# A change to a kernel

A Trainium2 kernel in raw Bass. Each change is traced through the code before it is run; then its result is given, and at the end why.

## The inputs

From the reference program:

~~~python
D_MODEL = 1024
BATCH = 1
SEQ = 256
DEPTH = 2
CHUNK = 64
N_MIXERS = 2
N_A = (DEPTH + 1) // 2
N_B = DEPTH // 2
NORM_EPS = 1e-6
MLA_HEADS = 8
QK_NOPE = 128
QK_ROPE = 64
QK_HEAD = QK_NOPE + QK_ROPE
V_HEAD = 128
Q_LORA = 384
KV_LORA = 256
ROPE_BASE = 10000.0
Q_BLOCK = 128
LRU_WIDTH = D_MODEL
LRU_HEADS = 8
LRU_BLOCK = LRU_WIDTH // LRU_HEADS
CONV_WIDTH = 4
LRU_C = 8.0
DENSE_FF = 2816
N_EXPERTS = 8
TOP_K = 2
EXPERT_FF = 3584
MAX_POS_OFFSET = 8192
kernel_name = "hybrid_mla_rglru_moe_stream_encoder"
~~~

The reference program's inputs, by name, type and shape:

~~~text
x: float32 [1, 256, 1024]
positions: int32 [1, 256]
norm_mix: float32 [2, 1024]
norm_ffn: float32 [2, 1024]
mla_w_in: float32 [1, 1024, 704]
mla_g_qa: float32 [1, 384]
mla_w_qb: float32 [1, 384, 1536]
mla_g_kva: float32 [1, 256]
mla_w_kvb: float32 [1, 256, 2048]
mla_g_qn: float32 [1, 192]
mla_g_kn: float32 [1, 192]
mla_w_o: float32 [1, 1024, 1024]
lru_w_in: float32 [1, 1024, 2048]
lru_b_in: float32 [1, 2048]
lru_conv_w: float32 [1, 4, 1024]
lru_conv_b: float32 [1, 1024]
lru_w_gate_a: float32 [1, 8, 128, 128]
lru_b_gate_a: float32 [1, 8, 128]
lru_w_gate_i: float32 [1, 8, 128, 128]
lru_b_gate_i: float32 [1, 8, 128]
lru_lambda: float32 [1, 1024]
lru_w_out: float32 [1, 1024, 1024]
lru_b_out: float32 [1, 1024]
ffn_w1: float32 [1, 1024, 2816]
ffn_w3: float32 [1, 1024, 2816]
ffn_w2: float32 [1, 2816, 1024]
moe_w_router: float32 [1, 1024, 8]
moe_b_router: float32 [1, 8]
moe_w1: float32 [1, 8, 1024, 3584]
moe_w3: float32 [1, 8, 1024, 3584]
moe_w2: float32 [1, 8, 3584, 1024]
~~~

## The kernel

This version passes the check below. Parts that the changes do not touch are left out, as marked.

~~~python
from contextlib import ExitStack
import numpy as np
import concourse.bass as bass
from concourse import mybir
ALU = mybir.AluOpType
ACT = mybir.ActivationFunctionType
AX = mybir.AxisListType
F32 = mybir.dt.float32
F32R = mybir.dt.float32r
I32 = mybir.dt.int32
U32 = mybir.dt.uint32
P = 128
BANK = 512
SBUF_BASE, SBUF_END = 16512, 229344
NORM_EPS = 1e-6
ROPE_BASE = 10000.0
UNIT = 2048
RAW_SLOTS = 14
# ... lines 19 to 22 left out
GROUP = 2
NEG = -1.0e30
MISS = 1000.0
NOWHERE = 512
# ... lines 27 to 33 left out
        self.nc, self.base, self.at, self.end = nc, base, base, base + size
    def take(self, name, shape, dtype=F32):
        size = 4 * int(np.prod(shape[1:]))
        tensor = self.nc.alloc_sbuf_tensor_at(name, shape, dtype, offset=self.at)
        self.at += (size + 31) // 32 * 32
        assert self.at <= self.end, (name, self.at, self.end)
        return tensor
# ... lines 41 to 45 left out
class Chain:
    def __init__(self, engine, sem):
        self.engine, self.sem, self.count = engine, sem, 0
# ... lines 49 to 51 left out
    def settle(self):
        self.engine.wait_ge(self.sem, self.count)
# ... lines 54 to 56 left out
def encoder_trunk(nc, x, positions, norm_mix, norm_ffn, mla_w_in, mla_g_qa, mla_w_qb, mla_g_kva,
# ... lines 58 to 61 left out
    _, SEQ, D = x.shape
    TT = SEQ // P
    KD = D // P
    Q_LORA, KV_LORA = mla_g_qa.shape[1], mla_g_kva.shape[1]
    QK_HEAD = mla_g_qn.shape[1]
    HEADS = mla_w_qb.shape[2] // QK_HEAD
# ... lines 68 to 75 left out
    LRU_HEADS, E = lru_w_gate_a.shape[1], moe_w1.shape[1]
# ... lines 77 to 110 left out
    MCOLS = [(c, min(CHUNK, EFF - c)) for c in range(0, EFF, CHUNK)]
    MSTEPS = len(MCOLS)
# ... lines 113 to 115 left out
    M_W1, M_W3, M_W2 = {}, {}, {}
# ... lines 117 to 130 left out
    N_BODY = len(body_units)
    UPS = [KD // (UNIT // w) for c0, w in MCOLS]
# ... lines 133 to 135 left out
    OCC = N_BODY // RAW_SLOTS
# ... lines 137 to 144 left out
    landed_at, count = [], [0] * RAW_SLOTS
# ... lines 146 to 151 left out
    slot_count = list(count)
    sbuf = Region(nc, SBUF_BASE, SBUF_END - SBUF_BASE)
    res = sbuf.take("residual", [P, TT, D])
    act_hi = sbuf.take("act_hi", [P, KD * SEQ], F32R)
    act_lo = sbuf.take("act_lo", [P, KD * SEQ], F32R)
    mid = sbuf.skip(18432)
    raw_region = sbuf.skip(RAW_SLOTS * UNIT * 4)
    hi_region = sbuf.skip(HI_SLOTS * UNIT * 4)
    w_hi = [Region(nc, hi_region.base + (i - N_PRE) % HI_SLOTS * UNIT * 4, UNIT * 4).take(f"w_hi{i}", [P, UNIT], F32R)
            for i in range(HI_SLOTS)]
    raw = [Region(nc, raw_region.base + i * UNIT * 4, UNIT * 4).take(f"w_raw{i}", [P, UNIT])
           for i in range(RAW_SLOTS)]
    w_lo = [Region(nc, raw_region.base + i * UNIT * 4, UNIT * 4).take(f"w_lo{i}", [P, UNIT], F32R)
            for i in range(RAW_SLOTS)]
    ident = sbuf.take("ident", [P, P])
    rows = sbuf.take("vector_rows", [P, P])
    lam = [sbuf.take(f"lam{i}", [P, LRU_HEADS]) for i in range(6)]
    cols = sbuf.take("vector_cols", [P, P])
    ones = sbuf.take("ones", [P, P])
    before = sbuf.take("before", [P, P])
    slot_ids = sbuf.take("slot_ids", [P, 2 * P])
    expert_ids = sbuf.take("expert_ids", [P, E])
    w_router = sbuf.take("w_router", [P, KD, E])
    b_router = sbuf.take("b_router", [P, E])
    sumsq = sbuf.take("sumsq", [P, 8])
    rstd = sbuf.take("rstd", [P, 8])
    minus_half = sbuf.take("minus_half", [P, 16])
    rank = sbuf.take("rank", [P, TT, E])
    gates = sbuf.take("gates", [P, TT, E, 2])
# ... lines 181 to 188 stand in the diff
    m = over(mid.base, 18432)
    trig = [m.take(f"trig{i}", [P, TT, HALF]) for i in range(4)]
    m = over(mid.base + 8192, 18432 - 8192)
    xn = m.take("x_normed", [P, TT, D])
    m = over(mid.base, 18432)
# ... lines 194 to 196 left out
    junk = over(mid.base + 8192, 8192).take("squares", [P, UNIT])
    m = over(mid.base, 18432)
    f_h = [m.take(f"ffn_h{i}", [P, BANK]) for i in range(2)]
    f_hi = m.take("ffn_h_hi", [P, BANK], F32R)
    f_lo = m.take("ffn_h_lo", [P, BANK], F32R)
    m = over(mid.base, 18432)
# ... lines 203 to 205 left out
    homes = [m.at] + [raw_region.base + slot_of(N_PRE - RAW_SLOTS + s) * UNIT * 4 for s in range(KEPT)]
# ... lines 207 to 214 left out
    m = over(mid.base, 18432)
    rx = m.take("router_x", [P, TT, D])
# ... lines 217 to 219 left out
    m = over(mid.base, 18432)
    e_h = m.take("expert_h", [P, CHUNK])
    hT_hi = m.take("expert_hT_hi", [P, CHUNK], F32R)
    hT_lo = m.take("expert_hT_lo", [P, CHUNK], F32R)
    m = over(hi_region.base + MOE_AHEAD * UNIT * 4, (HI_SLOTS - MOE_AHEAD) * UNIT * 4)
# ... lines 225 to 230 stand in the diff
    hcat_at = far.at
    hcat = far.take("hcat", [P, TT, CAT])
    lat_at = far.at
    lat_hi = far.take("latent_hi", [P, LAT, SEQ], F32R)
    lat_lo = far.take("latent_lo", [P, LAT, SEQ], F32R)
# ... lines 236 to 238 left out
    qT_at = far.at
# ... lines 240 to 245 left out
    pos_i = far.take("pos_i", [P, TT], I32)
# ... lines 247 to 260 left out
    R_MIX, R_FFN, R_QA, R_KVA, R_QN, R_KN, R_BIN, R_CW, R_CB, R_BA, R_BI, R_LAM, R_BO, R_GR = (
        0, 16, 32, 35, 37, 38, 39, 55, 87, 95, 103, 111, 119, 127)
    vectors = [
# ... lines 264 to 267 left out
        (R_QN, mla_g_qn[:, 0:NOPE]), (R_KN, mla_g_kn[:, 0:NOPE]),
        (R_BIN, lru_b_in.rearrange("l (k p) -> (l k) p", p=P)),
        (R_CW, lru_conv_w[0].rearrange("j (k p) -> (j k) p", p=P)),
        (R_CB, lru_conv_b.rearrange("l (k p) -> (l k) p", p=P)),
        (R_BA, lru_b_gate_a[0]), (R_BI, lru_b_gate_i[0]),
# ... lines 273 to 278 stand in the diff
        def sem(name):
            return ctx.enter_context(nc.semaphore(name))
        raw_landed = [sem(f"raw_landed{i}") for i in range(RAW_SLOTS)]
        hi_ready = sem("hi_ready")
        lo_ready = sem("lo_ready")
# ... lines 284 to 321 left out
        gain_rows, rx_ready, rx_turned, rxT_ready = (
            sem("gain_rows"), sem("rx_ready"), sem("rx_turned"), sem("rxT_ready"))
        tok_hi_ready, tok_lo_ready = sem("tok_hi_ready"), sem("tok_lo_ready")
        logits_ready, top_ready, top_exp, mask_ready, ranks_ready, routed = (
            sem("logits_ready"), sem("top_ready"), sem("top_exp"), sem("mask_ready"),
            sem("ranks_ready"), sem("routed"))
        sel_ready, gathered, slots_picked = sem("sel_ready"), sem("gathered"), sem("slots_picked")
        in_hi_ready, in_lo_ready = sem("in_hi_ready"), sem("in_lo_ready")
        gate_col_ready, token_ready = sem("gate_col_ready"), sem("token_ready")
# ... lines 331 to 336 stand in the diff
        block = ctx.enter_context(nc.Block())
        def experts(engine, body, prologue=None, last=None, extra=None):
            if prologue:
                prologue()
            for p in range(E // GROUP - 1 if last else E // GROUP):
                body(p * GROUP, p * GROUP, 0)
            if last:
                last(E - GROUP, E - GROUP, 0)
            engine.wait_ge(keys_sorted, 1)
            done = engine.alloc_register(f"passes_{engine.engine.name}")
            engine.reg_mov(done, E)
            with engine.Fori(0, OVERFLOWS) as r:
                key = engine.value_load(top_keys[0:1, bass.ds(r, 1)], min_val=0, max_val=SEQ * E + E - 1)
                with engine.If(key > P * E + E - 1):
                    e = engine.value_load(top_experts[0:1, bass.ds(r, 1)], min_val=0, max_val=E - 1)
                    (extra or body)(engine.snap(done, min_val=E, max_val=2 * E), e, P)
                    engine.reg_add(done, done, 1)
            return engine.snap(done, min_val=E, max_val=2 * E)
        def column(e):
# ... lines 356 to 369 stand in the diff
            return g % HI_SLOTS if g < N_PRE else (N_PRE + (g - N_PRE) % MOE_AHEAD) % HI_SLOTS
        @block.sync
        def _(sp):
            sp.dma_start(rows[0:R_FFN, :], vectors[0][1]).then_inc(mix_landed, 16)
            for i in range(TT):
                sp.dma_start(res[:, i, :], x[0, i * P:(i + 1) * P, :]).then_inc(x_landed, 16)
            for g, parts in enumerate(units):
# ... lines 377 to 379 left out
                elif g <= N_ATT + FAR_SLOTS:
# ... lines 381 to 387 left out
            def one_pass(base, d, e):
                one = slice(e, e + 1) if isinstance(e, int) else bass.ds(e, 1)
                w1, w3, w2 = (w[0, one] for w in (moe_w1, moe_w3, moe_w2))
                for u, (name, k0, n, c0, w) in enumerate(body_units):
                    src = {"w1": w1, "w3": w3, "w2": w2}[name][:, k0 * P:(k0 + n) * P, c0:c0 + w]
                    slot = slot_of(N_PRE + u)
                    dst = raw[slot][:, :].rearrange("p (k n) -> p k n", k=n)
                    if isinstance(base, int) and base + d * N_BODY + u < RAW_SLOTS:
                        sp.wait_ge(unit_used, min(N_PRE + u - RAW_SLOTS + KEPT + 1, N_PRE))
                    else:
                        sp.wait_ge(unit_used, base + (d * N_BODY + N_PRE + u - RAW_SLOTS + 1))
                    sp.dma_start(dst, src.rearrange("o (k p) n -> p (o k) n", p=P)).then_inc(raw_landed[slot], 16)
            def body(n, e, off):
                base = held(sp, n * N_BODY)
                for d in range(GROUP):
                    one_pass(base, d, e + d)
            def extra(n, e, off):
# ... lines 405 to 407 left out
        def _(pool):
            own = Chain(pool, pool_own)
            def power(dst, src, n, scale, bias, done):
                own.link(pool.tensor_scalar(dst, src, scale, bias, ALU.mult, ALU.add))
                pool.tensor_tensor(dst, dst, minus_half[:, 0:n], ALU.pow).then_inc(done, 1)
# ... lines 413 to 418 left out
            pool.affine_select(out=ident[:], in_=ident[:], compare_op=ALU.not_equal, fill=1.0,
                               base=0, pattern=[[-1, P]], channel_multiplier=1).then_inc(const_ready, 1)
# ... lines 421 to 436 left out
            own.step(pool.affine_select(out=before[:], in_=before[:], compare_op=ALU.is_gt, fill=0.0,
                                        base=0, pattern=[[1, P]], channel_multiplier=-1))
            own.step(pool.memset(mask[0:P // 2, P // 2:P], NEG))
            own.step(pool.iota(slot_ids[:], pattern=[[1, 2 * P]], base=0, channel_multiplier=0,
                               allow_small_or_imprecise_dtypes=True))
            own.step(pool.iota(expert_ids[:], pattern=[[1, E]], base=0, channel_multiplier=0,
                               allow_small_or_imprecise_dtypes=True))
            own.step(pool.memset(qrT[:], 0.0))
            own.step(pool.iota(gates[:, :, :, 1], pattern=[[P, TT], [0, E]], base=-NOWHERE, channel_multiplier=1,
# ... lines 446 to 457 left out
            own.settle()
            power(rsh[:, 0, :], ssh[:, 0, :], 16, 1.0 / QK_HEAD, NORM_EPS, head_rstd)
            pool.wait_ge(head_sq_act, 16)
            pool.wait_ge(head_sq, TT + 16)
# ... lines 462 to 487 stand in the diff
        def _(pe):
            def product(dst, a, b, start, stop):
                pe.matmul(dst, a[0], b[0], start=start, stop=False)
                pe.matmul(dst, a[0], b[1], start=False, stop=False)
# ... lines 492 to 505 left out
            pe.transpose(ps[:, 0, 0:R_FFN], rows[0:R_FFN, :], ident[0:R_FFN, 0:R_FFN]).then_inc(rows_turned, 1)
# ... lines 507 to 689 left out
            def lru_gates(s, done, count):
# ... lines 691 to 699 left out
                ins.then_inc(done, count)
# ... lines 701 to 739 left out
            for b in range(KD // 2):
                for kk in range(2):
                    for i in range(TT):
                        ins = pe.transpose(ps[:, b, kk * SEQ + i * P:kk * SEQ + (i + 1) * P],
                                           res[:, i, (2 * b + kk) * P:(2 * b + kk + 1) * P], ident[:])
                ins.then_inc(rx_turned, 1)
            pe.wait_ge(w_gained, KD)
            for i in range(TT):
                for k in range(KD):
                    pe.wait_ge(rxT_ready, k // 2 + 1)
                    ins = pe.matmul(ps[:, 6, i * E:(i + 1) * E], rxT[:, k, i * P:(i + 1) * P], w_router[:, k, :],
                                    start=k == 0, stop=k == KD - 1)
            ins.then_inc(logits_ready, 1)
            chosen = rsm[6]
            pe.wait_ge(mask_ready, 1)
            pe.matmul(ps[:, 7, 0:E], before[:], chosen[:, 0, :], start=True, stop=True)
            pe.matmul(ps[:, 7, E:2 * E], ones[:], chosen[:, 0, :], start=True, stop=False)
            pe.matmul(ps[:, 7, E:2 * E], before[:], chosen[:, 1, :], start=False, stop=True)
# ... lines 758 to 765 stand in the diff
                        for i in range(TT):
                            ins = pe.matmul(ps[:, k // per, k % per * GROUP * P:(k % per + 1) * GROUP * P],
                                            src[:, i * D + k * P:i * D + (k + 1) * P], sel[:, i, :],
                                            start=j == 0 and i == 0, stop=j == 1 and i == TT - 1)
# ... lines 770 to 800 stand in the diff
                            a = (in_hi[:, kk, col:col + P], in_lo[:, kk, col:col + P])
                            for b in range(w // BANK):
# ... lines 803 to 810 stand in the diff
                def down(t):
                    if t == 0 and not (isinstance(n, int) and n + d == 0):
                        pe.wait_ge(out_ready, h_base + h0)
                    for j in range(DOWNS[t]):
                        u = M_W2[t, j]
                        split(u)
                        pe.wait_ge(hT_lo_ready, v_base + (v0 + 2 * t + j // 2 + 1))
                        for k in range(2):
                            c = 2 * j + k
                            for b in range(2):
                                ins = product(ps[:, 4 + b, :], (hT_hi[:, c * P:(c + 1) * P], hT_lo[:, c * P:(c + 1) * P]),
                                              cols_of(N_PRE + u, k * D + b * BANK, BANK),
                                              t == 0 and c == 0, t == MSTEPS - 1 and c == 3)
# ... lines 824 to 833 stand in the diff
                    up(M_W1, t, 0)
                    up(M_W3, t, 2)
                    if t:
# ... lines 837 to 850 stand in the diff
            def hi(g):
                assert g == split[0], (g, split)
                split[0] += 1
                act.wait_ge(raw_landed[slot_of(g)], landed_at[g])
                if g >= HI_SLOTS:
                    act.wait_ge(unit_used, g - HI_SLOTS + 1)
                act.activation(w_hi[hi_slot(g)][:, 0:width[g]], raw[slot_of(g)][:, 0:width[g]],
                               ACT.Copy).then_inc(hi_ready, 1)
# ... lines 859 to 864 left out
            def norm_apply(i):
                act.wait_ge(rstd_ready, i + 1)
                act.activation(xn[:, 0, :], res[:, 0, :], ACT.Copy, scale=rstd[:, 0:1]).then_inc(xn0_ready, 1)
            def norm_hi(i, gain):
                for k in range(KD):
                    act.wait_ge(xn_turned, 4 * i + k // 2 + 1)
                    act.activation(act_hi[:, k * SEQ:(k + 1) * SEQ], ps[:, 4 + k // 2, k % 2 * SEQ:(k % 2 + 1) * SEQ],
                                   ACT.Copy, scale=cols[:, gain + k:gain + k + 1]).then_inc(act_hi_ready, 1)
# ... lines 873 to 878 left out
            for i in range(TT):
                act.wait_ge(rstd_ready, 1)
                for c in range(2):
                    w = CAT // 2
                    act.activation(hcat[:, i, c * w:(c + 1) * w], ps[:, 2 * i + c, 0:w], ACT.Copy,
                                   scale=rstd[:, i:i + 1]).then_inc(cat_ready, 1)
            hi(6)
            act.wait_ge(cols_ready, 3)
            for c in range(LAT):
                act.wait_ge(lat_turned, min(c // 2 * 2 + 2, LAT))
                act.activation(lat_hi[:, c, :], ps[:, 4 + c // 2, c % 2 * SEQ:(c % 2 + 1) * SEQ], ACT.Copy,
                               scale=cols[:, R_QA + c:R_QA + c + 1]).then_inc(lat_hi_ready, 1)
# ... lines 891 to 900 left out
            def copy_kv(j):
                act.wait_ge(unit_used, U_KV[j] + 1)
                for c in range(2):
                    src = ps[:, 4 * j + c, :].rearrange("p (h d) -> p h d", h=2)
                    h = 4 * j + 2 * c
                    act.activation(kn[:, 0, h:h + 2, :], src[:, :, 0:NOPE], ACT.Copy,
                                   scale=rstd[:, 4:5]).then_inc(kv0_copied, 1)
                    act.activation(vt[:, 0, h:h + 2, :], src[:, :, NOPE:], ACT.Copy,
                                   scale=rstd[:, 4:5]).then_inc(kv0_copied, 1)
# ... lines 910 to 920 left out
            for j in range(3):
                hi(9 + j)
                act.wait_ge(unit_used, U_Q[j] + 1)
                for i in range(TT):
                    q_flat = qn[:, i, :, :].rearrange("p h d -> p (h d)")
                    act.activation(q_flat[:, j * BANK:(j + 1) * BANK], ps[:, 2 * j + i, :], ACT.Copy,
                                   scale=rstd[:, 2 + i:3 + i]).then_inc(q_copied, 1)
            act.wait_ge(head_rstd, 1)
            for h in range(HEADS):
                act.activation(kn[:, 0, h, :], kn[:, 0, h, :], ACT.Copy, scale=rsh[:, 0, h:h + 1]).then_inc(kn0_scaled, 1)
# ... lines 931 to 933 left out
            for b in range(0, 12, 2):
# ... lines 935 to 937 left out
                if b < 4:
                    act.activation(qT[:, 2 * b:2 * b + 2, :], src, ACT.Copy,
                                   scale=cols[:, R_QN:R_QN + 1]).then_inc(kqT_act, 1)
                elif b < 8:
                    act.activation(kT[:, 2 * (b - 4):2 * (b - 4) + 2, :], src, ACT.Copy,
                                   scale=cols[:, R_KN:R_KN + 1]).then_inc(kqT_act, 1)
                elif b < 10:
                    act.activation(krT[:, 2 * (b - 8):2 * (b - 8) + 2, :], src, ACT.Copy).then_inc(kqT_act, 1)
                else:
                    h = 4 * (b - 10)
                    act.activation(qrT[0:ROPE, h:h + 4:2, :], src[0:ROPE], ACT.Copy).then_inc(kqT_act, 1)
                    act.activation(qrT[ROPE:P, h + 1:h + 4:2, :], src[ROPE:P], ACT.Copy).then_inc(kqT_act, 1)
            def exps(h):
# ... lines 951 to 953 left out
                for i in range(TT):
                    at = slice(i * P, i * P + (i + 1) * P)
                    act.activation(pr[h % 4][:, at], ps[:, h % 4, at], ACT.Exp, bias=smax[:, h, i:i + 1],
                                   scale=rsh[:, 1, i * HEADS + h:i * HEADS + h + 1],
                                   accum_out=ssum[:, h, i:i + 1]).then_inc(exp_ready, 1)
            def probs_T(h):
# ... lines 960 to 962 left out
                act.activation(prT[h % 2][:], ps[:, 4 + h % 2, 0:3 * P], ACT.Copy).then_inc(probsT_ready, 1)
            def head_hi(h):
                act.wait_ge(pv_ready, h + 1)
                act.activation(act_hi[:, h * SEQ:(h + 1) * SEQ], ps[:, 6 + h % 2, 0:SEQ],
                               ACT.Copy).then_inc(o_hi_ready, 1)
# ... lines 968 to 984 left out
            def f_split(s):
                act.wait_ge(f_h_ready, s + 1)
                act.activation(f_hi[:], f_h[s % 2][:], ACT.Copy).then_inc(f_hi_ready, 1)
# ... lines 988 to 1010 left out
            def conv_hi(s):
                act.wait_ge(conv_ready, 2 * (s + 1))
                act.activation(lc_hi[:], xc[s][:], ACT.Copy).then_inc(xc_hi_ready, 1)
# ... lines 1014 to 1027 left out
            def exps_of(s):
                for c in range(2):
                    h = 2 * s + c
                    act.activation(ra[s][:, c, :], ra[s][:, c, :], ACT.Exp, scale=decay[:, 1, h:h + 1]).then_inc(at_ready, 1)
# ... lines 1032 to 1040 left out
            def out_hi(s):
                act.wait_ge(y_ready, s + 1)
                act.activation(ly_hi[s][:], iu[s][:], ACT.Copy).then_inc(y_hi_ready, 1)
# ... lines 1044 to 1081 left out
            for b in range(KD // 2):
                act.wait_ge(rx_turned, b + 1)
                act.activation(rxT[:, 2 * b:2 * b + 2, :], ps[:, b, :].rearrange("p (k t) -> p k t", k=2),
                               ACT.Copy).then_inc(rxT_ready, 1)
            for i in range(TT):
                act.wait_ge(rx_ready, 2 * (i + 1))
                act.activation(act_hi[:, i * D:(i + 1) * D], rx[:, i, :], ACT.Copy).then_inc(tok_hi_ready, 1)
# ... lines 1089 to 1103 stand in the diff
                    act.wait_ge(raw_landed[slot], l_base + landed)
                    act.wait_ge(unit_used, u_base + (u0 + u - MOE_AHEAD + 1))
                    act.activation(w_hi[hi_slot(N_PRE + u)][:], raw[slot][:], ACT.Copy).then_inc(hi_ready, 1)
                def silu(t):
                    w = MCOLS[t][1]
                    act.wait_ge(unit_used, u_base + (u0 + M_W1[t, UPS[t] - 1] + 1))
                    act.activation(e_h[:, 0:w], ps[:, 0:w // BANK, :].rearrange("p b n -> p (b n)"),
                                   ACT.Silu).then_inc(silu_ready, 1)
                def turned(t):
                    for b in range(MCOLS[t][1] // BANK):
                        act.wait_ge(h_turned, v_base + (v0 + 2 * t + b + 1))
# ... lines 1115 to 1140 stand in the diff
                act.wait_ge(unit_used, u_base + (u0 + N_BODY))
                act.wait_ge(gate_col_ready, n + (d + 1))
                if not (isinstance(n, int) and n + d == 0):
# ... lines 1144 to 1161 stand in the diff
            split = [0]
            def lo(g):
                assert g == split[0], (g, split)
                split[0] += 1
                dve.wait_ge(hi_ready, g + 1)
                s, h, w = slot_of(g), hi_slot(g), width[g]
                dve.tensor_tensor(w_lo[s][:, 0:w], raw[s][:, 0:w], w_hi[h][:, 0:w].bitcast(F32),
                                  ALU.subtract).then_inc(lo_ready, 1)
# ... lines 1170 to 1179 left out
            def norm_lo(i, gain):
                for k in range(KD):
                    dve.wait_ge(act_hi_ready, KD * i + k // 2 * 2 + 2)
                    at = slice(k * SEQ, (k + 1) * SEQ)
                    dve.scalar_tensor_tensor(out=act_lo[:, at], in0=ps[:, 4 + k // 2, k % 2 * SEQ:(k % 2 + 1) * SEQ],
                                             scalar=cols[:, gain + k:gain + k + 1], in1=act_hi[:, at].bitcast(F32),
                                             op0=ALU.mult, op1=ALU.subtract).then_inc(act_lo_ready, 1)
# ... lines 1187 to 1213 left out
            for c in range(LAT):
                dve.wait_ge(lat_hi_ready, min(c // 2 * 2 + 2, LAT))
                dve.scalar_tensor_tensor(out=lat_lo[:, c, :], in0=ps[:, 4 + c // 2, c % 2 * SEQ:(c % 2 + 1) * SEQ],
                                         scalar=cols[:, R_QA + c:R_QA + c + 1], in1=lat_hi[:, c, :].bitcast(F32),
                                         op0=ALU.mult, op1=ALU.subtract).then_inc(lat_lo_ready, 1)
# ... lines 1219 to 1228 left out
            def rope(x1, x2, o1, o2, shape, done=None):
# ... lines 1230 to 1235 left out
                for ins in (dve.tensor_tensor(o1, t[0], t[1], ALU.subtract),
                            dve.tensor_tensor(o2, t[2], t[3], ALU.add)):
                    ins.then_inc(done, 1) if done else own.step(ins)
# ... lines 1239 to 1311 left out
            def normalise(h):
                dve.wait_ge(exp_ready, 2 * h + 2)
                own.link(dve.reciprocal(sinv[:, h, :], ssum[:, h, :]))
                for i in range(TT):
                    at = slice(i * P, i * P + (i + 1) * P)
                    dve.tensor_scalar(pr[h % 4][:, at], pr[h % 4][:, at], sinv[:, h, i:i + 1], None,
                                      ALU.mult).then_inc(probs_ready, 1)
            def head_lo(h):
                dve.wait_ge(o_hi_ready, h + 1)
                at = slice(h * SEQ, (h + 1) * SEQ)
                dve.tensor_tensor(act_lo[:, at], ps[:, 6 + h % 2, 0:SEQ], act_hi[:, at].bitcast(F32),
                                  ALU.subtract).then_inc(o_lo_ready, 1)
# ... lines 1324 to 1331 left out
            def add_residual(last_unit, n):
                for i in range(TT):
                    for c in range(2):
# ... lines 1335 to 1338 left out
                        at = slice(c * BANK, (c + 1) * BANK)
                        dve.tensor_tensor(res[:, i, at], res[:, i, at], ps[:, 2 * i + c, :], ALU.add).then_inc(res_ready, 1)
# ... lines 1341 to 1347 left out
            def f_mult(s):
# ... lines 1349 to 1354 left out
                dve.tensor_tensor(f_lo[:], f_h[s % 2][:], f_hi[:].bitcast(F32), ALU.subtract).then_inc(f_lo_ready, 1)
# ... lines 1356 to 1410 left out
            def conv_lo(s):
                dve.wait_ge(xc_hi_ready, s + 1)
                dve.tensor_tensor(lc_lo[:], xc[s][:], lc_hi[:].bitcast(F32), ALU.subtract).then_inc(xc_lo_ready, 1)
# ... lines 1414 to 1431 left out
            def out_lo(s):
                dve.wait_ge(y_hi_ready, s + 1)
                dve.tensor_tensor(ly_lo[s][:], iu[s][:], ly_hi[s][:].bitcast(F32), ALU.subtract).then_inc(y_lo_ready, 1)
# ... lines 1435 to 1475 left out
            for i in range(TT):
                for c in range(2):
                    at = slice(c * BANK, (c + 1) * BANK)
                    dve.scalar_tensor_tensor(out=rx[:, i, at], in0=res[:, i, at], scalar=rstd[:, i:i + 1],
                                             in1=ps[:, 4 + c, :], op0=ALU.mult, op1=ALU.mult).then_inc(rx_ready, 1)
            for i in range(TT):
                dve.wait_ge(tok_hi_ready, i + 1)
                at = slice(i * D, (i + 1) * D)
                dve.tensor_tensor(act_lo[:, at], rx[:, i, :], act_hi[:, at].bitcast(F32),
                                  ALU.subtract).then_inc(tok_lo_ready, 1)
            logits, top, diff, ediff, first, second, chosen, weight, idx_f, tmp = rsm
# ... lines 1487 to 1497 left out
            dve.tensor_tensor(diff[:, :, 0:1], top[:, :, 1:2], top[:, :, 0:1], ALU.subtract).then_inc(top_ready, 1)
# ... lines 1499 to 1501 left out
            own.step(dve.tensor_tensor(first[:], ids, idx_f[:, :, 0:1].to_broadcast(shape), ALU.is_equal))
            own.link(dve.tensor_tensor(second[:], ids, idx_f[:, :, 1:2].to_broadcast(shape), ALU.is_equal))
            dve.tensor_tensor(chosen[:], first[:], second[:], ALU.add).then_inc(mask_ready, 1)
# ... lines 1505 to 1508 left out
            own.step(dve.tensor_tensor(first[:], first[:], weight[:, :, 0:1].to_broadcast(shape), ALU.mult))
            own.link(dve.tensor_tensor(second[:], second[:], weight[:, :, 1:2].to_broadcast(shape), ALU.mult))
            own.step(dve.tensor_tensor(gates[:, :, :, 0], first[:], second[:], ALU.add))
            dve.wait_ge(ranks_ready, 1)
            own.link(dve.tensor_scalar(tmp[:], ps[:, 7, 0:TT * E].rearrange("p (i e) -> p i e", e=E), MISS, None, ALU.add))
# ... lines 1514 to 1516 left out
            dve.wait_ge(tok_lo_ready, 2)
            dve.scalar_tensor_tensor(out=keys[:], in0=ps[:, 7, 2 * E:3 * E], scalar=float(E), in1=expert_ids[:],
                                     op0=ALU.mult, op1=ALU.add).then_inc(routed, 1)
            def select(e, c, off):
# ... lines 1521 to 1536 stand in the diff
                    dve.tensor_tensor(w_lo[s][:], raw[s][:], w_hi[h][:].bitcast(F32),
                                      ALU.subtract).then_inc(lo_ready, 1)
                def mult(t):
                    w = MCOLS[t][1]
                    dve.wait_ge(unit_used, u_base + (u0 + M_W3[t, UPS[t] - 1] + 1))
                    dve.wait_ge(silu_ready, t_base + (t0 + t + 1))
                    dve.tensor_tensor(e_h[:, 0:w], e_h[:, 0:w], ps[:, 2:2 + w // BANK, :].rearrange("p b n -> p (b n)"),
                                      ALU.mult).then_inc(h_ready, 1)
                def turned(t):
                    for b in range(MCOLS[t][1] // BANK):
                        dve.wait_ge(hT_hi_ready, v_base + (v0 + 2 * t + b + 1))
                        at = slice(b * BANK, (b + 1) * BANK)
                        dve.tensor_tensor(hT_lo[:, at], ps[:, 6 + b, :], hT_hi[:, at].bitcast(F32),
# ... lines 1550 to 1576 stand in the diff
                if kind in ("mid", "next"):
                    lo_of(N_BODY + MOE_AHEAD - 1)
            def first_tokens():
# ... lines 1580 to 1598 stand in the diff
        "ffn_w3", "ffn_w2", "moe_w_router", "moe_b_router", "moe_w1", "moe_w3", "moe_w2"]
def kernel(**inputs):
    import numpy as _np
    import concourse.bacc as _bacc
    from concourse import mybir as _mybir
# ... lines 1604 to 1609 left out
    args = [nc.dram_tensor(name, a.shape, _mybir.dt.from_np(a.dtype), kind="ExternalInput").ap()
            for name, a in arrays.items()]
    shape = inputs["x"].shape
    args.append(nc.dram_tensor("out_dram", shape, _mybir.dt.float32, kind="ExternalOutput").ap())
    encoder_trunk(nc, *args)
    return _run(nc, [arrays], core_ids=[0]).results[0]["out_dram"]
~~~

## The check

Each version is built for the chip and then run in the instruction-level simulator with its race detector on. The run must end, and the outputs must be finite and agree with the reference within bounds. A version can fail by a data race, a semaphore race, a deadlock, NaN or inf, wrong values, a read of memory that it has not written, or a refusal by the build. The simulator fills memory that was never written with NaN and refuses most reads of bytes that still belong to an earlier tile. The race detector takes semaphore waits and drains, with what follows from them, as order. Queue order serves between TensorE's matmuls and transposes, except in the row-tile case below; on another engine it does not order a compute instruction's write after an earlier compute instruction's read, whatever the distance. It also counts as data races, when nothing orders them, two engines on one PSUM bank and 32-partition quadrant, reads included; two matmuls from different row tiles of one tiling mode into one bank and quadrant; and two Pool instructions in which different Q7 cores both read or both write the same 16 partitions, the cores being counted from each operand's start partition. A wait on an engine's compute instruction covers its earlier compute instructions. Most reads of SBUF or PSUM bytes last written under another tensor's name are refused, padding included.

## Change 1, to the kernel above

~~~diff
--- before.py
+++ after.py
@@ -181,8 +181,8 @@
     keys, keys_down, key_at = sbuf.take("keys", [P, E]), sbuf.take("keys_down", [P, E]), sbuf.take("key_at", [P, E], U32)
     top_keys = sbuf.take("top_keys", [P, E], I32)
     top_experts = sbuf.take("top_experts", [P, E], I32)
-    slot_gate = sbuf.take("slot_gate", [P, 2])
-    slot_token = sbuf.take("slot_token", [P, 1], I32)
+    slot_gate = sbuf.take("slot_gate", [P, GROUP])
+    slot_token = sbuf.take("slot_token", [P, GROUP], I32)
     decay = sbuf.take("decay", [P, 2, LRU_HEADS])
     def over(base, size):
         return Region(nc, base, size)
@@ -225,6 +225,7 @@
     in_hi = m.take("expert_in_hi", [P, KD, GROUP * P], F32R)
     in_lo = m.take("expert_in_lo", [P, KD, GROUP * P], F32R)
     sel = m.take("select", [P, TT, GROUP * P], F32R)
+    fetched_x = m.take("fetched_rows", [P, D])
     m = over(mid.base + 18432 - 4096, 4096)
     y_out = m.take("expert_out", [P, D])
     far = over(raw_region.base + ATT_SLOTS * UNIT * 4, (RAW_SLOTS - ATT_SLOTS) * UNIT * 4)
@@ -273,6 +274,7 @@
         (R_LAM, lru_lambda.rearrange("l (k p) -> (l k) p", p=P)),
         (R_BO, lru_b_out.rearrange("l (k p) -> (l k) p", p=P)),
     ]
+    normed = nc.dram_tensor("normed_tokens", [SEQ, D], F32, kind="Internal").ap()
     ctx = ExitStack()
     with ctx:
         ps = ctx.enter_context(nc.psum_tensor("ps", [P, 8, BANK], F32))
@@ -331,6 +333,7 @@
         silu_ready, h_ready = sem("silu_ready"), sem("h_ready")
         h_turned, hT_hi_ready, hT_lo_ready = sem("h_turned"), sem("hT_hi_ready"), sem("hT_lo_ready")
         out_ready, added = sem("out_ready"), sem("added")
+        rows_stored, fetched, in_turned = sem("rows_stored"), sem("fetched"), sem("in_turned")
         keys_sorted = sem("keys_sorted")
         dve_own, pool_own, out_sem = sem("dve_own"), sem("pool_own"), sem("out_sem")
         R_PRE = 3 * 2 * TT
@@ -356,14 +359,8 @@
             return slice(e, e + 1) if isinstance(e, int) else bass.ds(e, 1)
         TURNS = sum(w // BANK for _, w in MCOLS)
         IN_BANKS = KD * GROUP * P // BANK
-        def pass_bases(engine, n, extra):
-            g = n - (E - E // GROUP) if extra else (n // GROUP if isinstance(n, int) else None)
-            per_group = (IN_BANKS, GROUP * TT)
-            if g is None:
-                gathers = [engine.snap(n * (f // GROUP)) for f in per_group]
-            else:
-                gathers = [held(engine, g * f) for f in per_group]
-            return [held(engine, n * f) for f in (N_BODY, MSTEPS, TURNS, 2, 4)] + [n] + gathers
+        def pass_bases(engine, n):
+            return [held(engine, n * f) for f in (N_BODY, MSTEPS, TURNS, 2)] + [n]
         def held(engine, value):
             return value if isinstance(value, int) else engine.snap(value)
         def hi_slot(g):
@@ -462,26 +459,36 @@
             power(rsh[:, 1, :], ssh[:, 1, :], 16, 1.0, QK_HEAD * NORM_EPS, head_rstd)
             for i in range(1, 4):
                 norm(i)
-            pool.wait_ge(routed, 1)
+            pool.wait_ge(rx_ready, 2 * TT)
+            for i in range(TT):
+                pool.dma_start(normed[i * P:(i + 1) * P, :], rx[:, i, :]).then_inc(rows_stored, 16)
+            pool.wait_ge(rows_stored, 16 * TT)
             pool.wait_ge(res_ready, R_PRE)
             for i in range(TT):
                 pool.dma_start(out[0, i * P:(i + 1) * P, :], res[:, i, :]).then_inc(out_sem, 16)
             pool.wait_ge(out_sem, 16 * TT)
-            def add_tokens(n):
-                pool.wait_ge(gate_col_ready, n + 1)
-                pool.tensor_scalar(slot_token[:], slot_gate[:, 1:2], float(NOWHERE), None, ALU.add).then_inc(token_ready, 1)
+            def fetch(n, c):
+                pool.wait_ge(token_ready, n + 1)
+                if n > GROUP:
+                    pool.wait_ge(in_turned, 2 * (n - GROUP))
+                pool.indirect_dma_start(fetched_x[:], None, normed, bass.IndirectOffsetOnAxis(ap=slot_token[:, c:c + 1], axis=0),
+                                        bounds_check=SEQ - 1, oob_is_err=False).then_inc(fetched, 16)
+            def add_tokens(n, c):
                 pool.wait_ge(token_ready, n + 1)
                 pool.wait_ge(out_ready, 2 * n + 2)
-                pool.indirect_dma_start(out[0], bass.IndirectOffsetOnAxis(ap=slot_token[:, 0:1], axis=0), y_out[:], None,
+                pool.indirect_dma_start(out[0], bass.IndirectOffsetOnAxis(ap=slot_token[:, c:c + 1], axis=0), y_out[:], None,
                                         bounds_check=SEQ - 1, oob_is_err=False, compute_op=ALU.add).then_inc(added, 16)
                 pool.wait_ge(added, 16 * n + 16)
             for n in range(E):
-                add_tokens(n)
+                if GROUP <= n + 1 < E:
+                    fetch(n + 1, (n + 1) % GROUP)
+                add_tokens(n, n % GROUP)
             pool.wait_ge(keys_sorted, 1)
             for r in range(OVERFLOWS):
                 key = pool.value_load(top_keys[0:1, r:r + 1], min_val=0, max_val=SEQ * E + E - 1)
                 with pool.If(key > P * E + E - 1):
-                    add_tokens(E + r)
+                    fetch(E + r, 0)
+                    add_tokens(E + r, 0)
         def split_ap(g):
             return w_hi[hi_slot(g)], w_lo[slot_of(g)]
         @block.tensor
@@ -758,8 +765,8 @@
             pe.matmul(ps[:, 7, 2 * E:3 * E], ones[:], chosen[:, 0, :], start=True, stop=False)
             pe.matmul(ps[:, 7, 2 * E:3 * E], ones[:], chosen[:, 1, :], start=False,
                       stop=True).then_inc(ranks_ready, 1)
-            def gather(base, s_base):
-                pe.wait_ge(sel_ready, s_base + GROUP * TT)
+            def gather():
+                pe.wait_ge(sel_ready, GROUP * TT)
                 per = BANK // (GROUP * P)
                 for k in range(KD):
                     for j, src in enumerate((act_hi, act_lo)):
@@ -770,31 +777,47 @@
                     if k % per == per - 1:
                         ins.then_inc(gathered, 1)
             def one_pass(bases, d, e, kind):
-                u_base, t_base, v_base, h_base, s_base, n, g_base, gs_base = bases
+                u_base, t_base, v_base, h_base, n = bases
                 u0, t0, v0, h0 = d * N_BODY + N_PRE, d * MSTEPS, d * TURNS, d * 2
                 col = d * P
+                first = n + d if isinstance(n, int) else None
                 def split(u):
                     pe.wait_ge(lo_ready, u_base + (u0 + u + 1))
                 def turn(t):
                     pe.wait_ge(h_ready, t_base + (t0 + t + 1))
                     if t == 0:
-                        pe.wait_ge(gate_col_ready, n + (d + 1))
+                        if first is None:
+                            pe.wait_ge(token_ready, held(pe, n + 1))
+                        else:
+                            pe.wait_ge(token_ready, min(first + 2, E))
                     for c in range(MCOLS[t][1] // P):
                         ins = pe.transpose(ps[:, 6 + c // 4, c % 4 * P:(c % 4 + 1) * P], e_h[:, c * P:(c + 1) * P], ident[:])
                         if c % 4 == 3:
                             ins.then_inc(h_turned, 1)
-                def pick_slots():
+                def pick_slots(e, c, number):
+                    pe.wait_ge(sel_ready, held(pe, number * TT))
+                    at = SEQ + 2 * c
                     for i in range(TT):
-                        ins = pe.matmul(ps[:, 7, SEQ:SEQ + 2], sel[:, i, col:col + P].bitcast(F32),
+                        ins = pe.matmul(ps[:, 7, at:at + 2], sel[:, i, c * P:(c + 1) * P].bitcast(F32),
                                         gates[:, i, column(e), :].rearrange("p e c -> p (e c)"), start=i == 0, stop=i == TT - 1)
                     ins.then_inc(slots_picked, 1)
+                def turn_in(number):
+                    pe.wait_ge(fetched, held(pe, 16 * number))
+                    for k in range(KD):
+                        ins = pe.transpose(ps[:, 2 + k // 4, k % 4 * P:(k % 4 + 1) * P], fetched_x[:, k * P:(k + 1) * P], ident[:])
+                        if k % 4 == 3:
+                            ins.then_inc(in_turned, 1)
                 def up(table, t, first_bank):
                     c0, w = MCOLS[t]
                     for j in range(UPS[t]):
                         u = table[t, j]
                         split(u)
-                        if t == 0 and table is M_W1 and j < 2:
-                            pe.wait_ge(in_lo_ready, g_base + (2 if j == 0 else IN_BANKS))
+                        if t == 0 and table is M_W1:
+                            if first is not None and first < GROUP:
+                                if j < 2:
+                                    pe.wait_ge(in_lo_ready, (2, IN_BANKS)[j])
+                            elif j in (0, 2):
+                                pe.wait_ge(in_lo_ready, h_base + (h0 + 1 + j // 2))
                         name, k0, nk, _, _ = body_units[u]
                         for k in range(nk):
                             kk = k0 + k
@@ -803,8 +826,12 @@
                                 ins = product(ps[:, first_bank + b, :], a, cols_of(N_PRE + u, k * w + b * BANK, BANK),
                                               kk == 0, kk == KD - 1)
                         ins.then_inc(unit_used, 1)
-                        if u == M_W1[0, 1]:
-                            pick_slots()
+                        if u == M_W3[0, UPS[0] - 1]:
+                            if first == 0:
+                                for c in range(GROUP):
+                                    pick_slots(c, c, GROUP)
+                            elif first is not None and first + 1 < E:
+                                pick_slots(first + 1, (first + 1) % GROUP, first + 2)
                         for turned in range(MSTEPS - 1):
                             if u == TURN_AT[turned]:
                                 turn(turned)
@@ -824,10 +851,11 @@
                         ins.then_inc(unit_used, 1)
                         if u == TURN_AT[MSTEPS - 1]:
                             turn(MSTEPS - 1)
-                            if kind == "next":
-                                gather(g_base + KD * GROUP * P // BANK, gs_base + GROUP * TT)
+                            if first is not None and GROUP <= first + 1 < E:
+                                turn_in(first)
                 if kind == "extra":
-                    gather(g_base, gs_base)
+                    pick_slots(e, 0, n + 1)
+                    turn_in(n - 1)
                 for t in range(MSTEPS):
                     if t:
                         pe.wait_ge(silu_ready, t_base + (t0 + t))
@@ -837,14 +865,14 @@
                         down(t - 1)
                 down(MSTEPS - 1)
             def first_tokens():
-                gather(0, 0)
+                gather()
             def group(n, e, off, kind):
-                bases = pass_bases(pe, n, False)
+                bases = pass_bases(pe, n)
                 for d in range(GROUP):
                     one_pass(bases, d, e + d, "mid" if d < GROUP - 1 else kind)
             experts(pe, lambda n, e, off: group(n, e, off, "next"), first_tokens,
                     lambda n, e, off: group(n, e, off, "last"),
-                    lambda n, e, off: one_pass(pass_bases(pe, n, True), 0, e, "extra"))
+                    lambda n, e, off: one_pass(pass_bases(pe, n), 0, e, "extra"))
         @block.scalar
         def _(act):
             split = [0]
@@ -1089,15 +1117,21 @@
             act.wait_ge(top_ready, 1)
             act.activation(rsm[3][:, :, 0:1], rsm[2][:, :, 0:1], ACT.Exp).then_inc(top_exp, 1)
             act.wait_ge(routed, 1)
-            def take_in(base):
+            def take_rows(count, c):
+                for b in range(2):
+                    act.wait_ge(in_turned, held(act, count + (b + 1)))
+                    act.activation(in_hi[:, 4 * b:4 * (b + 1), c * P:(c + 1) * P],
+                                   ps[:, 2 + b, :].rearrange("p (k t) -> p k t", k=4), ACT.Copy).then_inc(in_hi_ready, 1)
+            def take_in():
                 per = BANK // (GROUP * P)
                 for b in range(IN_BANKS):
-                    act.wait_ge(gathered, base + (b + 1))
+                    act.wait_ge(gathered, b + 1)
                     act.activation(in_hi[:, per * b:per * (b + 1), :], ps[:, b, :].rearrange("p (k t) -> p k t", k=per),
                                    ACT.Copy).then_inc(in_hi_ready, 1)
             def one_pass(bases, d, l_base, kind):
-                u_base, t_base, v_base, h_base, s_base, n, g_base, gs_base = bases
+                u_base, t_base, v_base, h_base, n = bases
                 u0, t0, v0, h0 = d * N_BODY + N_PRE, d * MSTEPS, d * TURNS, d * 2
+                first = n + d if isinstance(n, int) else None
                 def hi_of(u):
                     slot = slot_of(N_PRE + u)
                     landed = slot_count[slot] + 16 * (d * OCC + u // RAW_SLOTS + 1)
@@ -1115,26 +1149,20 @@
                         act.activation(hT_hi[:, b * BANK:(b + 1) * BANK], ps[:, 6 + b, :], ACT.Copy).then_inc(hT_hi_ready, 1)
                 if kind == "extra":
                     hi_of(0)
-                    take_in(g_base)
+                    take_rows(2 * n - 2 * GROUP, 0)
                     for u in range(1, MOE_AHEAD):
                         hi_of(u)
                 for u in range(MOE_AHEAD, N_BODY):
                     hi_of(u)
                     done = u - MOE_AHEAD
-                    if done == M_W1[0, 1]:
-                        act.wait_ge(slots_picked, n + (d + 1))
-                        if not (isinstance(n, int) and n + d == 0):
-                            act.wait_ge(token_ready, n + d)
-                            act.wait_ge(out_ready, h_base + h0)
-                        act.activation(slot_gate[:], ps[:, 7, SEQ:SEQ + 2], ACT.Copy).then_inc(gate_col_ready, 1)
                     for t in range(MSTEPS):
                         if done == TURN_AT[t]:
                             turned(t)
                     for t in range(MSTEPS):
                         if done == M_W1[t, UPS[t] - 1]:
                             silu(t)
-                if kind == "next":
-                    take_in(g_base + IN_BANKS)
+                if first is not None and GROUP <= first + 1 < E:
+                    take_rows(2 * (first + 1 - GROUP), (first + 1) % GROUP)
                 if kind in ("mid", "next"):
                     for u in range(MOE_AHEAD - 1):
                         hi_of(N_BODY + u)
@@ -1144,18 +1172,19 @@
                     act.wait_ge(added, held(act, 16 * (n + d)))
                 for b in range(2):
                     act.activation(y_out[:, b * BANK:(b + 1) * BANK], ps[:, 4 + b, :], ACT.Copy,
-                                   scale=slot_gate[:, 0:1]).then_inc(out_ready, 1)
+                                   scale=slot_gate[:, d:d + 1]).then_inc(out_ready, 1)
                 if kind in ("mid", "next"):
                     hi_of(N_BODY + MOE_AHEAD - 1)
             def first_tokens():
-                take_in(0)
+                take_in()
+                act.wait_ge(rows_stored, 16 * TT)
             def group(n, e, off, kind):
-                bases, l_base = pass_bases(act, n, False), held(act, n * (16 * OCC))
+                bases, l_base = pass_bases(act, n), held(act, n * (16 * OCC))
                 for d in range(GROUP):
                     one_pass(bases, d, l_base, "mid" if d < GROUP - 1 else kind)
             experts(act, lambda n, e, off: group(n, e, off, "next"), first_tokens,
                     lambda n, e, off: group(n, e, off, "last"),
-                    lambda n, e, off: one_pass(pass_bases(act, n, True), 0, held(act, n * (16 * OCC)), "extra"))
+                    lambda n, e, off: one_pass(pass_bases(act, n), 0, held(act, n * (16 * OCC)), "extra"))
         @block.vector
         def _(dve):
             own = Chain(dve, dve_own)
@@ -1521,16 +1550,32 @@
                 for i in range(TT):
                     dve.tensor_scalar(sel[:, i, c * P:(c + 1) * P], slot_ids[:, off:off + P], rank[:, i, column(e)], None,
                                       ALU.is_equal).then_inc(sel_ready, 1)
-            def take_in(base):
+            def take_rows(count, c):
+                for b in range(2):
+                    dve.wait_ge(in_hi_ready, held(dve, count + (b + 1)))
+                    at = slice(4 * b, 4 * (b + 1))
+                    dve.tensor_tensor(in_lo[:, at, c * P:(c + 1) * P], ps[:, 2 + b, :].rearrange("p (k t) -> p k t", k=4),
+                                      in_hi[:, at, c * P:(c + 1) * P].bitcast(F32), ALU.subtract).then_inc(in_lo_ready, 1)
+            def take_slots(number, c, outs):
+                dve.wait_ge(slots_picked, held(dve, number + 1))
+                if not (isinstance(outs, int) and outs <= 0):
+                    dve.wait_ge(out_ready, held(dve, 2 * outs))
+                    dve.wait_ge(added, held(dve, 16 * outs))
+                at = SEQ + 2 * c
+                dve.tensor_copy(slot_gate[:, c:c + 1], ps[:, 7, at:at + 1]).then_inc(gate_col_ready, 1)
+                dve.tensor_scalar(slot_token[:, c:c + 1], ps[:, 7, at + 1:at + 2], float(NOWHERE), None,
+                                  ALU.add).then_inc(token_ready, 1)
+            def take_in():
                 per = BANK // (GROUP * P)
                 for b in range(IN_BANKS):
-                    dve.wait_ge(in_hi_ready, base + (b + 1))
+                    dve.wait_ge(in_hi_ready, b + 1)
                     at = slice(per * b, per * (b + 1))
                     dve.tensor_tensor(in_lo[:, at, :], ps[:, b, :].rearrange("p (k t) -> p k t", k=per),
                                       in_hi[:, at, :].bitcast(F32), ALU.subtract).then_inc(in_lo_ready, 1)
             def one_pass(bases, d, e, off, kind):
-                u_base, t_base, v_base, h_base, s_base, n, g_base, gs_base = bases
+                u_base, t_base, v_base, h_base, n = bases
                 u0, t0, v0, h0 = d * N_BODY + N_PRE, d * MSTEPS, d * TURNS, d * 2
+                first = n + d if isinstance(n, int) else None
                 def lo_of(u):
                     dve.wait_ge(hi_ready, u_base + (u0 + u + 1))
                     s, h = slot_of(N_PRE + u), hi_slot(N_PRE + u)
@@ -1550,27 +1595,31 @@
                                           ALU.subtract).then_inc(hT_lo_ready, 1)
                 if kind == "extra":
                     dve.wait_ge(slots_picked, n)
-                    for c in range(GROUP):
-                        select(e, c, off)
+                    select(e, 0, off)
+                    take_slots(n, 0, n)
                     lo_of(0)
-                    take_in(g_base)
+                    take_rows(2 * n, 0)
                     for u in range(1, MOE_AHEAD):
                         lo_of(u)
                 for u in range(MOE_AHEAD, N_BODY):
                     done = u - MOE_AHEAD
                     lo_of(u)
-                    if done == M_W1[0, UPS[0] - 1] and kind == "next":
-                        dve.wait_ge(slots_picked, n + (d + 1))
-                        for c in range(GROUP):
-                            select(e + (c + 1), c, 0)
+                    if done == M_W1[0, UPS[0] - 1] and first is not None and GROUP <= first + 1 < E:
+                        select(first + 1, (first + 1) % GROUP, 0)
+                    if done == M_W3[0, UPS[0] - 1]:
+                        if first == 0:
+                            for c in range(GROUP):
+                                take_slots(c, c, 0)
+                        elif first is not None and first + 1 < E:
+                            take_slots(first + 1, (first + 1) % GROUP, first)
                     for t in range(MSTEPS):
                         if done == TURN_AT[t]:
                             turned(t)
                     for t in range(MSTEPS):
                         if done == M_W3[t, UPS[t] - 1] - 1:
                             mult(t)
-                if kind == "next":
-                    take_in(g_base + IN_BANKS)
+                if first is not None and GROUP <= first + 1 < E:
+                    take_rows(2 * (first + 1), (first + 1) % GROUP)
                 if kind in ("mid", "next"):
                     for u in range(MOE_AHEAD - 1):
                         lo_of(N_BODY + u)
@@ -1580,19 +1629,19 @@
                 dve.wait_ge(routed, 1)
                 for c in range(GROUP):
                     select(c, c, 0)
-                take_in(0)
+                take_in()
                 own.link(dve.max(keys_down[:], keys[:]))
                 own.step(dve.max_index(key_at[:], keys_down[:], keys[:]))
                 own.step(dve.tensor_copy(top_keys[:], keys_down[:]))
                 own.settle()
                 dve.tensor_copy(top_experts[:], key_at[:]).then_inc(keys_sorted, 1)
             def group(n, e, off, kind):
-                bases = pass_bases(dve, n, False)
+                bases = pass_bases(dve, n)
                 for d in range(GROUP):
                     one_pass(bases, d, e + d, off, "mid" if d < GROUP - 1 else kind)
             experts(dve, lambda n, e, off: group(n, e, off, "next"), first_tokens,
                     lambda n, e, off: group(n, e, off, "last"),
-                    lambda n, e, off: one_pass(pass_bases(dve, n, True), 0, e, off, "extra"))
+                    lambda n, e, off: one_pass(pass_bases(dve, n), 0, e, off, "extra"))
 _INS = ["x", "positions", "norm_mix", "norm_ffn", "mla_w_in", "mla_g_qa", "mla_w_qb", "mla_g_kva", "mla_w_kvb",
         "mla_g_qn", "mla_g_kn", "mla_w_o", "lru_w_in", "lru_b_in", "lru_conv_w", "lru_conv_b", "lru_w_gate_a",
         "lru_b_gate_a", "lru_w_gate_i", "lru_b_gate_i", "lru_lambda", "lru_w_out", "lru_b_out", "ffn_w1",
~~~

### Trace

1. The hunks in order.
 - `slot_gate` and `slot_token` become [P, GROUP].
 - `fetched_x` [P, D] is added after `sel` in the hi region.
 - DRAM `normed` is added.
 - Semaphores `rows_stored`, `fetched`, `in_turned` are added.
 - `pass_bases` drops the gather bases.
 - Pool: the `routed` wait goes; `rx` is stored to `normed`; `fetch` (indirect gather) is added; the token conversion moves to DVE.
 - PE: `gather` runs only once; `turn(0)` waits on `token_ready`; `pick_slots` moves after W3 of step 0 and takes a column `c` of bank 7; `turn_in` transposes into banks 2 and 3; `in_lo_ready` waits are renumbered.
 - ACT: `take_rows` is added; the gate copy out of bank 7 is removed with its waits; `rows_stored` wait added; scale uses `slot_gate[:, d:d + 1]`.
 - DVE: `take_rows` and `take_slots` are added; `select` is done per expert.

2. Space. `in_hi` 8192 + `in_lo` 8192 + `sel` 2048 = 18432 bytes, which already needs three 8192-byte slots (24576). With `fetched_x` the sum is 22528, so it fits. `slot_token` grows from 4 to 8 bytes inside a 32-byte pad.

3. Store of `rx`. Pool waits `rx_ready` 4, and DVE gives 2 per token tile, so 4 is reached. It waits `rows_stored` 32 before any gather from `normed`. `e_h` overlays `rx`; ACT's `rows_stored` wait in `first_tokens` precedes the first `silu`. `hT_hi` is also written by ACT after it, and `hT_lo` begins at mid + 8192, past `rx`. The removed `routed` wait guarded nothing that the new waits leave open: `res` is covered by `res_ready` R_PRE.

4. Constants. `hT` uses two banks per 1024-wide step, so MCOLS is 1024, 1024, 1024, 512: MSTEPS 4, UPS 4, 4, 4, 2. IN_BANKS = 8·256/512 = 4.

5. Input counts. The initial `take_in` raises `in_hi_ready` and `in_lo_ready` to 4. In pass 1 ACT `take_rows(0, 0)` waits `in_turned` 1, 2; DVE `take_rows(4, 0)` waits `in_hi_ready` 5, 6. Pass 2 on PE waits h_base + h0 + 1 = 5 and then 6. Pass 4: 9 and 10, supplied by pass 3. Pass 7: 15 and 16, supplied by pass 6. The counts agree.

6. Banks 2 and 3 in `turn_in`. It follows `turn(3)`, which waits `h_ready` for `mult(3)`, the last reader of bank 2; bank 3 was read by `mult(2)`. The next W3 write follows `in_lo_ready` 2f + 2, after both engines have read. ACT has finished bank b before DVE starts on it. These banks are ordered.

7. `take_slots` overwrite. In pass 1 `take_slots(2, 0, 1)` waits `out_ready` 2 and `added` 16, so pass 0's gate and token columns are free. In pass 6, `take_slots(7, 1, 6)` waits 12 and 96. Pool's `fetch(2, 0)` waits `token_ready` 3, which needs only `add_tokens(0)`, already earlier in Pool's order. `turn_in(1)` waits `fetched` 16, given by `fetch(2, 0)`. Pass 7's `turn(0)` waits min(9, 8) = 8. No cycle appears.

8. Bank 7 in pass 0. PE runs, after the last unit of W3 step 0:
 `for c in range(GROUP): pick_slots(c, c, GROUP)`.
 Both calls wait `sel_ready` 4, already true from `first_tokens`. Call 0 writes `ps[:, 7, 256:258]` and raises `slots_picked` to 1. Call 1 at once writes `ps[:, 7, 258:260]` and raises it to 2.
 DVE runs `take_slots(0, 0, 0)`, whose wait is `dve.wait_ge(slots_picked, held(dve, number + 1))`, that is 1. With `outs` 0 the other waits are skipped. It then reads `ps[:, 7, 256:257]` by `tensor_copy` and `ps[:, 7, 257:258]` by `tensor_scalar`.
 Question: does anything place these two reads after PE's second pick, or that pick after the reads?

9. DVE side. Just before, DVE ran `lo_of(u)` with u = M_W3[0,3] + MOE_AHEAD, which waits `hi_ready`. ACT's `hi_of(u)` waits `unit_used` for N_PRE + M_W3[0,3] + 1. PE puts that increment on the unit's product, before the picks, so it says nothing about pick 1. `slots_picked` 1 covers only pick 0. The next DVE wait, for 2, comes after both reads.
 PE side. Pick 1's only wait is `sel_ready` 4. `token_ready` is first awaited in `turn(0)`, later.
 So the matmuls of pick 1 and the DVE reads of slot 0 are unordered, on bank 7 and all four quadrants. Different columns do not help: the Trainium skill's PSUM page says a TensorE write and a VectorE read in one bank and quadrant collide even at disjoint columns. The old code picked once per pass and reached `turn` only after `gate_col_ready`, so this overlap is new. It occurs in pass 0 on every input.

10. Other passes. Pass 1 onward makes one pick and one `take_slots`, then `turn(0)` waits `token_ready` first + 2. The extra pass waits `token_ready` n + 1. Those are ordered.

11. Empty slots in `fetched_x`. An expert gets about 64 of 128 slots. An empty slot sums to 0, so its token is 512, beyond `bounds_check=SEQ - 1`, and the gather presumably skips that row. No printed line fills `fetched_x` first, and `turn_in` transposes all 128 rows. Those bytes last belonged to `w_hi`. Whether the simulator treats the skipped rows as written is unknown; the Trainium skill does not say. If it does not, this may be a refused read in pass 1, since most such reads are refused. It comes after the pass 0 conflict.

12. Extra pass. DVE waits `slots_picked` n = 8 before `select`, and picks by then number 2 + 6 = 8. PE waits `sel_ready` 18 after 16 earlier increments plus 2. `turn_in(7)` waits `fetched` 112 = 16·7, matching six main fetches plus one. These agree.

13. Weighing. The bank 7 conflict of steps 8 and 9 is present whatever the schedule and is met in pass 0. The unfilled rows of step 11 are only possible and come in pass 1. The forecast is a data race report on PSUM bank 7 between PE's second slot pick and DVE's read of the first.

Verdict before the run: it fails with a data race (chance of passing: 6 in 100).

### Result

The version failed with a data race.

~~~text
PsumBankConflict: PSUM bank conflict (core 0): DVE READ(ps) and the earlier PE WRITE(ps) both use PSUM bank 7, partitions 0-31, and nothing orders them: the earlier instruction is PE instruction #2532 and engine DVE is only synchronized with PE instructions through #2530.
Prior Instruction I-4316 :  PE Matmult out=[dt.float32@ps_set+3842:[[4096, 128], [1, 2]]] in=[dt.float32@gates_105_set+18:[[32, 128], [1, 2]], dt.float32@select_175_set+384:[[512, 128], [1, 128]]] start_tensor_calc=False stop_tensor_calc=True tile_size=(128, 128) tile_position=(0, 0)  update:S[slots_picked]++1
Current Instruction I-12747 : DVE TensorCopy wait:S[slots_picked]>=1 out=[dt.float32@slot_gate_111_set:[[2, 128], [1, 1]]] in=[dt.float32@ps_set+3840:[[4096, 128], [1, 1]]]  update:S[gate_col_ready]++1
  F
~~~

## Trying a fix

Steps 8 and 9 found it: PE #2532 is pick 1, writing ps 3842; DVE's TensorCopy at 3840 waits `slots_picked` 1, covering PE through #2530. DVE must wait for `GROUP` picks before either read. Step 11's unfilled `fetched_x` rows need a memset.

~~~diff
--- before.py
+++ after.py
@@ -468,4 +468,5 @@
                 pool.dma_start(out[0, i * P:(i + 1) * P, :], res[:, i, :]).then_inc(out_sem, 16)
             pool.wait_ge(out_sem, 16 * TT)
+            own.link(pool.memset(fetched_x[:], 0.0))
             def fetch(n, c):
                 pool.wait_ge(token_ready, n + 1)
@@ -1609,4 +1610,5 @@
                     if done == M_W3[0, UPS[0] - 1]:
                         if first == 0:
+                            dve.wait_ge(slots_picked, GROUP)
                             for c in range(GROUP):
                                 take_slots(c, c, 0)
~~~

Both picks precede the first read, and PE's `turn(0)` waits `token_ready` 2, so its next bank 7 write follows both slots' reads. PE reaches pick 1 without needing DVE's reads, so no cycle arises. The memset follows `res_ready` R_PRE, likely after the last `w_hi` use there, and `link` should order it before the gather. Left-out lines and the gather's skipped rows remain the risk; passing is likely. Chance of passing: 83 in 100.

The patched version passed the check.

The run confirms that waiting for `GROUP` picks cures the bank 7 fault; the patched version was not run on a chip. Slot 0's reads now follow pick 1; before, nothing ordered them. The try's "must" is too strong: raising `slots_picked` only after both picks, with matching counts, or holding pick 1 until `token_ready` 1 would also order the two, though neither was run. The first try's "need a memset" is not shown. Its place rests partly on left-out lines.

## Why change 1 failed

The check's rule decides: a TensorE write and a VectorE read on one PSUM bank and quadrant need an order, whatever their columns. Before the change, each pass made one pick, and PE's `turn` waited for `gate_col_ready` before writing bank 7 again.

The Trainium skill's PSUM page reports that such a meeting raises `PSUM_COLLISION` and that readers mostly get wrong data. A chip could therefore get wrong gates or tokens; that is not run.

The trace in hindsight. The trace's forecast was right, and steps 8 and 9 decided it. Step 10 says that pass 1 onward makes one pick and one `take_slots`, but pass 7 makes neither, since `first + 1 < E` fails there; its conclusion stands. The recounts agree: 22528 bytes, 8 picks (2 + 6), `sel_ready` 16 + 2 = 18, `fetched` 16·7 = 112, and `min(9, 8)` = 8.

Step 11 left open whether rows skipped by `bounds_check=SEQ - 1` make `turn_in` read refused bytes. The patched version fills `fetched_x` before the first gather, so its run does not answer that question. Step 4's widths rest on left-out lines for the kernel's `CHUNK`, supported by the two turn banks.

To carry over. When a change batches several TensorE writes into one PSUM bank and quadrant and hands each over by its own semaphore count, check that every read by another engine is ordered against the later writes too: either the reader waits for the last write of the batch, or the next write waits for the read. Disjoint columns of one bank and quadrant still collide.
